# A change to a kernel

A Trainium2 kernel in Tile for eight cores. Each change is traced through the code before it is run; then its result is given, and at the end why.

## The inputs

From the reference program:

~~~python
D_MODEL = 1024
BATCH = 1
SEQ = 256
DEPTH = 1
D_RNN = 1024
RG_BLOCKS = 4
RG_BW = D_RNN // RG_BLOCKS
CONV_W = 4
RG_C = 8.0
N_HEADS = 16
N_KV = 4
HEAD_DIM = 64
HPG = N_HEADS // N_KV
CMP_LEN = 32
CMP_STRIDE = 16
CMP_HID = 256
SEL_LEN = 64
SEL_TOPN = 16
WINDOW = 512
Q_BLK = 64
D_FF = -(-8 * D_MODEL // (3 * 256)) * 256
EPS = 1e-6
FORCE_SCORE = 1e6
Q_W = N_HEADS * HEAD_DIM
KV_W = N_KV * HEAD_DIM
IN_SPLITS = (D_RNN, D_RNN, Q_W, KV_W, KV_W, KV_W, KV_W, KV_W, KV_W, 3 * N_HEADS, 2 * D_MODEL)
D_IN = sum(IN_SPLITS)
kernel_name = "hawk_nsa_parallel_gated_hybrid"
_drawn_inputs = setup_float32
def setup_float32(seed: int = 0) -> dict:
    key = jax.random.key(0)
    ks = jax.random.split(key, 32)
    f32 = jnp.float32
    L = DEPTH
    def nrm(k, shape, fan_in):
        return jax.random.normal(k, shape, f32) * (fan_in ** -0.5)
    a0 = jax.random.uniform(ks[8], (L, D_RNN), f32, 0.9, 0.999)
    return {
        "x": jax.random.normal(ks[0], (BATCH, SEQ, D_MODEL), f32),
        "norm1": 1.0 + 0.02 * jax.random.normal(ks[1], (L, D_MODEL), f32),
        "w_in": nrm(ks[2], (L, D_MODEL, D_IN), D_MODEL),
        "conv_w": nrm(ks[3], (L, CONV_W, D_RNN), CONV_W),
        "conv_b": 0.01 * jax.random.normal(ks[4], (L, D_RNN), f32),
        "rg_wa": nrm(ks[5], (L, RG_BLOCKS, RG_BW, RG_BW), RG_BW),
        "rg_ba": 0.01 * jax.random.normal(ks[6], (L, D_RNN), f32),
        "rg_wi": nrm(ks[7], (L, RG_BLOCKS, RG_BW, RG_BW), RG_BW),
        "rg_bi": 0.01 * jax.random.normal(ks[9], (L, D_RNN), f32),
        "rg_lambda": jnp.log(a0) - jnp.log1p(-a0),
        "q_norm": 1.0 + 0.02 * jax.random.normal(ks[10], (L, HEAD_DIM), f32),
        "k_norm": 1.0 + 0.02 * jax.random.normal(ks[11], (L, 3, HEAD_DIM), f32),
        "cmp_pos_k": 0.02 * jax.random.normal(ks[12], (L, CMP_LEN, HEAD_DIM), f32),
        "cmp_pos_v": 0.02 * jax.random.normal(ks[13], (L, CMP_LEN, HEAD_DIM), f32),
        "cmp_k_w1": nrm(ks[14], (L, CMP_LEN * HEAD_DIM, CMP_HID), CMP_LEN * HEAD_DIM),
        "cmp_k_w2": nrm(ks[15], (L, CMP_HID, HEAD_DIM), CMP_HID),
        "cmp_v_w1": nrm(ks[16], (L, CMP_LEN * HEAD_DIM, CMP_HID), CMP_LEN * HEAD_DIM),
        "cmp_v_w2": nrm(ks[17], (L, CMP_HID, HEAD_DIM), CMP_HID),
        "w_rg_out": nrm(ks[18], (L, D_RNN, D_MODEL), D_RNN),
        "w_nsa_out": nrm(ks[19], (L, Q_W, D_MODEL), Q_W),
        "w_o": nrm(ks[20], (L, D_MODEL, D_MODEL), D_MODEL),
        "norm2": 1.0 + 0.02 * jax.random.normal(ks[21], (L, D_MODEL), f32),
        "w_gate": nrm(ks[22], (L, D_MODEL, D_FF), D_MODEL),
        "w_up": nrm(ks[23], (L, D_MODEL, D_FF), D_MODEL),
        "w_down": nrm(ks[24], (L, D_FF, D_MODEL), D_FF),
    }
def setup_float32(seed=0):
    import zlib
    import numpy as np
    out = dict(_drawn_inputs(seed))
    spreads = {}
    factors = {'norm1': 6.776,
     'conv_b': 7.174,
     'rg_ba': 38.505,
     'rg_bi': 34.521,
     'q_norm': 8.0,
     'k_norm': 8.0,
     'cmp_pos_k': 41.208,
     'cmp_pos_v': 64.0,
     'norm2': 13.037}
    for name, (base, spread) in spreads.items():
        noise = np.random.default_rng([zlib.crc32(name.encode()), seed]).standard_normal(out[name].shape)
        drawn = base * np.exp(spread * noise) if base else spread * noise
        out[name] = __import__('jax').numpy.asarray(drawn.astype(out[name].dtype))
    for name, factor in factors.items():
        out[name] = (out[name] * factor).astype(out[name].dtype)
    return out
def setup_inputs():
    return {k: jnp.asarray(v).astype(jnp.bfloat16) for k, v in setup_float32(0).items()}
~~~

## The kernel

This version passes the check below.

~~~python
import contextlib
import concourse.bass as bass
from concourse import mybir
from concourse.masks import make_identity
F32 = mybir.dt.float32
BF = mybir.dt.bfloat16
ALU = mybir.AluOpType
ACTF = mybir.ActivationFunctionType
AX = mybir.AxisListType
C8 = ("core_a", "core_b", "hbm")
C4 = ("core_a", "core_b")
GROUPS = [list(range(8))]
def input_shard_spec():
    return {
        "conv_w": (None, None, C4),
        "conv_b": (None, C4),
        "rg_wa": (None, C4, None, "hbm"),
        "rg_wi": (None, C4, None, "hbm"),
        "rg_ba": (None, C8),
        "rg_bi": (None, C8),
        "rg_lambda": (None, C8),
        "w_rg_out": (None, C8, None),
        "w_nsa_out": (None, C8, None),
        "w_gate": (None, None, C8),
        "w_up": (None, None, C8),
        "w_down": (None, C8, None),
    }
def kernel(tc, ins, outs):
    nc = tc.nc
    V, S, G, T, SP = nc.vector, nc.scalar, nc.gpsimd, nc.tensor, nc.sync
    x, w_in, out = ins["x"], ins["w_in"][0], outs[0]
    with (
        tc.sbuf_pool(name="cst", bufs=1) as cst,
        tc.sbuf_pool(name="wts", bufs=1) as wts,
        tc.sbuf_pool(name="act", bufs=1) as act,
        tc.sbuf_pool(name="tmp", bufs=2) as tmp,
        tc.psum_pool(name="pa", bufs=2) as pool_a,
        tc.psum_pool(name="pb", bufs=3) as pool_s,
        tc.psum_pool(name="pr", bufs=2) as pool_r,
        tc.psum_pool(name="pc", bufs=1) as pool_c,
        contextlib.ExitStack() as stack,
    ):
        def ps(shape, dt=F32, name="p", tag="a"):
            pool = {"a": pool_a, "s": pool_s, "r": pool_r, "c": pool_c}[tag]
            return pool.tile(shape, dt, name=name, tag=tag)
        order = contextlib.ExitStack()
        order.enter_context(tc.manual_schedule())
        xin = act.tile([128, 2, 1024], BF, name="xin")
        prow1 = cst.tile([8, 128], BF, name="prow1")
        prowA = cst.tile([12, 128], BF, name="prowA")
        prowB = cst.tile([36, 128], BF, name="prowB")
        prow2 = cst.tile([8, 128], BF, name="prow2")
        lamc = cst.tile([128, 1], BF, name="lamc")
        SP.dma_start(out=xin[:, 0], in_=x[0, 0:128])
        S.dma_start(out=xin[:, 1], in_=x[0, 128:256])
        S.dma_start(out=prow1[:], in_=ins["norm1"][0].rearrange("(k p) -> k p", p=128))
        S.dma_start(out=lamc[:], in_=ins["rg_lambda"][0].rearrange("(p o) -> p o", o=1))
        sp_pid = SP.snap(SP.partition_id())
        sp_grp = SP.snap(sp_pid // 2)
        ident = cst.tile([128, 128], BF, name="ident")
        make_identity(nc, ident[:])
        one1 = cst.tile([128, 2], F32, name="one1")
        V.memset(one1[:], 1.0)
        V.memset(prowB[:], 0.0)
        ones = cst.tile([128, 128], BF, name="ones")
        V.memset(ones[:], 1.0)
        wz = cst.tile([128, 512], BF, name="wz")
        V.memset(wz[:], 0.0)
        def preload(func, after, name):
            d = cst.tile([128, 1], F32, name=name)
            S.activation(out=d[:], in_=after, func=func, scale=0.0, bias=1.0)
        def warm(n, tag="r"):
            p = ps([128, 512], name="pwarm", tag=tag)
            for _ in range(n):
                T.matmul(p[:], lhsT=ones[:], rhs=wz[:], start=True, stop=True)
        preload(ACTF.Softplus, one1[:, 0:1], "dm0")
        for dst, src in ((prowA[0:8, :], ins["conv_w"][0].rearrange("w (h p) -> (w h) p", p=128)),
                         (prowA[8:10, :], ins["conv_b"][0].rearrange("(h p) -> h p", p=128)),
                         (prowA[10:11, :], ins["rg_ba"][:, :]), (prowA[11:12, :], ins["rg_bi"][:, :]),
                         (prowB[0:1, 0:64], ins["q_norm"][:, :]), (prowB[0:1, 64:128], ins["q_norm"][:, :]),
                         (prowB[1:2, :], ins["k_norm"][0, 1:3].rearrange("(o a) d -> o (a d)", o=1)),
                         (prowB[2:3, 0:64], ins["k_norm"][:, 0])):
            G.dma_start(out=dst, in_=src)
        wi = w_in.rearrange("(k p) n -> p k n", p=128)
        w_q = wts.tile([128, 8, 128], BF, name="w_q")
        w_nat = wts.tile([128, 8, 304], BF, name="w_nat")
        w_rx = wts.tile([128, 8, 256], BF, name="w_rx")
        w_ry = wts.tile([128, 8, 128], BF, name="w_ry")
        w_kv = wts.tile([128, 8, 3, 64], BF, name="w_kv")
        w_mg = wts.tile([128, 8, 2, 128], BF, name="w_mg")
        KV0 = 3072
        w_c1 = wts.tile([128, 2, 16, 256], BF, name="w_c1")
        w_c2 = wts.tile([128, 2, 2, 64], BF, name="w_c2")
        w_a = wts.tile([128, 2, 2, 128], BF, name="w_a")
        w_ro = wts.tile([128, 1024], BF, name="w_ro")
        w_no = wts.tile([128, 1024], BF, name="w_no")
        SP.dma_start(out=w_q[:], in_=wi[:, :, bass.ds(sp_pid * 128 + 2048, 128)])
        SP.dma_start(out=w_rx[:], in_=wi[:, :, bass.ds(sp_grp * 256, 256)])
        SP.dma_start(out=w_a[:, 0], in_=ins["rg_wa"][0, 0].rearrange("(k p) n -> p k n", p=128))
        SP.dma_start(out=w_a[:, 1], in_=ins["rg_wi"][0, 0].rearrange("(k p) n -> p k n", p=128))
        for dst, src in ((0, 2), (1, 4), (2, 3), (3, 5)):
            SP.dma_start(out=w_nat[:, :, dst * 64:(dst + 1) * 64],
                         in_=wi[:, :, bass.ds(sp_grp * 64 + (KV0 + src * 256), 64)])
        SP.dma_start(out=w_nat[:, :, 256:304], in_=wi[:, :, 4608:4656])
        for m in range(2):
            SP.dma_start(out=w_kv[:, :, m, :], in_=wi[:, :, bass.ds(sp_grp * 64 + (KV0 + m * 256), 64)])
        SP.dma_start(out=w_c1[:, 0], in_=ins["cmp_k_w1"][0].rearrange("(j p) h -> p j h", p=128))
        SP.dma_start(out=w_c2[:, 0], in_=ins["cmp_k_w2"][0].rearrange("(j p) h -> p j h", p=128))
        SP.dma_start(out=w_ry[:], in_=wi[:, :, bass.ds(sp_pid * 128 + 1024, 128)])
        SP.dma_start(out=w_c1[:, 1], in_=ins["cmp_v_w1"][0].rearrange("(j p) h -> p j h", p=128))
        SP.dma_start(out=w_c2[:, 1], in_=ins["cmp_v_w2"][0].rearrange("(j p) h -> p j h", p=128))
        SP.dma_start(out=w_mg[:, :, 0, :], in_=wi[:, :, bass.ds(sp_pid * 128 + 4656, 128)])
        SP.dma_start(out=w_ro[:], in_=ins["w_rg_out"][0])
        SP.dma_start(out=w_mg[:, :, 1, :], in_=wi[:, :, bass.ds(sp_pid * 128 + 5680, 128)])
        SP.dma_start(out=w_no[:], in_=ins["w_nsa_out"][0])
        xown = act.tile([128, 1024], BF, name="xown")
        V.memset(xown[:], 0.0)
        SP.dma_start(out=xown[0:32, :], in_=x[0, bass.ds(sp_pid * 32, 32), :])
        w_o = wts.tile([128, 8, 1024], BF, name="w_o")
        for k in (0, 4):
            SP.dma_start(out=w_o[:, k:k + 4], in_=ins["w_o"][0, k * 128:k * 128 + 512].rearrange("(k p) n -> p k n", p=128))
        w_g = wts.tile([128, 8, 352], BF, name="w_g")
        SP.dma_start(out=w_g[:], in_=ins["w_gate"][0].rearrange("(k p) n -> p k n", p=128))
        w_u = wts.tile([128, 8, 352], BF, name="w_u")
        w_d = wts.tile([128, 3, 1024], BF, name="w_d")
        mhalf = cst.tile([128, 8], F32, name="mhalf")
        V.memset(mhalf[:], -0.5)
        qz = act.tile([128, 4, 256], BF, name="qz")
        V.memset(qz[:], 0.0)
        perm = cst.tile([128, 128], BF, name="perm")
        V.tensor_copy(perm[:, 0:64], ident[:, 64:128])
        V.tensor_copy(perm[:, 64:128], ident[:, 0:64])
        bones = cst.tile([128, 2], BF, name="bones")
        V.memset(bones[:], 0.0)
        V.memset(bones[0:64, 0:1], 1.0)
        V.memset(bones[64:128, 1:2], 1.0)
        mask = cst.tile([128, 128], BF, name="mask")
        V.memset(mask[:], 0.0)
        v_pid = V.snap(V.partition_id())
        v_half = V.snap(v_pid % 2)
        zx = act.tile([128, 2, 260], BF, name="zx")
        V.memset(zx[:, :, 0:3], 0.0)
        cb = ps([128, 512], name="cb", tag="c")
        warm(4)
        par1 = cst.tile([128, 8], F32, name="par1")
        ssx = act.tile([128, 2], F32, name="ssx")
        sq = tmp.tile([128, 1024], BF, name="sq")
        S.activation(out=sq[:], in_=xin[:, 0, :], func=ACTF.Square, accum_out=ssx[:, 0:1])
        pTs = [ps([128, 2, 256], BF, name="pT", tag=t) for t in "sssr"]
        def x_trans(i):
            for k in range(8):
                T.transpose(pTs[k // 2][:, k % 2, i * 128:(i + 1) * 128], xin[:, i, k * 128:(k + 1) * 128], ident[:])
        def pT(k):
            return pTs[k // 2][:, k % 2, :]
        x_trans(0)
        pps1 = ps([128, 8], BF, name="pps1")
        T.transpose(pps1[:], prow1[:], ident[0:8, 0:8])
        x_trans(1)
        sq = tmp.tile([128, 1024], BF, name="sq")
        V.tensor_tensor_reduce(out=sq[:], in0=xin[:, 1, :], in1=xin[:, 1, :], scale=1.0, scalar=0.0,
                               op0=ALU.mult, op1=ALU.add, accum_out=ssx[:, 1:2])
        V.tensor_copy(par1[:], pps1[:])
        V.tensor_scalar(out=ssx[:], in0=ssx[:], scalar1=1.0 / 1024, scalar2=1e-6, op0=ALU.mult, op1=ALU.add)
        rsx = act.tile([128, 2], F32, name="rsx")
        G.tensor_tensor(out=rsx[:], in0=ssx[:], in1=mhalf[:, 0:2], op=ALU.pow)
        eqk = act.tile([128, 2], F32, name="eqk")
        V.tensor_scalar(out=eqk[:], in0=ssx[:], scalar1=1e-6, scalar2=None, op0=ALU.mult)
        hT = act.tile([128, 8, 256], BF, name="hT")
        def projT(w, name, tag="a", p=None, ks=range(8)):
            if p is None:
                p = ps([128, 256], name=name, tag=tag)
            for k in ks:
                T.matmul(p[:], lhsT=w(k), rhs=hT[:, k, :], start=(k == 0), stop=(k == 7))
            return p
        sp = cst.tile([128, 1], F32, name="sp")
        S.activation(out=sp[:], in_=lamc[:], func=ACTF.Softplus, scale=-1.0)
        pq = ps([128, 256], name="pq")
        for a in range(4):
            S.activation(out=hT[:, a, :], in_=pT(a), func=ACTF.Copy, scale=par1[:, a:a + 1])
            V.tensor_scalar(out=hT[:, a + 4, :], in0=pT(a + 4), scalar1=par1[:, a + 4:a + 5], scalar2=None, op0=ALU.mult)
            for k in (a, a + 4):
                T.matmul(pq[:], lhsT=w_q[:, k, :], rhs=hT[:, k, :], start=(k == 0), stop=(k == 7))
        sp4 = cst.tile([128, 2], F32, name="sp4")
        hrs = act.tile([128, 2], F32, name="hrs")
        dg = act.tile([128, 2, 2, 128], BF, name="dg")
        Rb = act.tile([128, 256], F32, name="Rb")
        parA = cst.tile([128, 12], F32, name="parA")
        parB = cst.tile([128, 36], F32, name="parB")
        gk = cst.tile([128, 2], F32, name="gk")
        hb = cst.tile([128, 2], F32, name="hb")
        cdiag = cst.tile([128, 8, 128], BF, name="cdiag")
        ident2 = cst.tile([128, 32], BF, name="ident2")
        g2h = cst.tile([128, 8], F32, name="g2h")
        cmask = cst.tile([128, 2, 15], BF, name="cmask")
        cval = cst.tile([128, 2], F32, name="cval")
        gtv = act.tile([128, 2, 2], F32, name="gtv")
        posb = cst.tile([128, 32], BF, name="posb")
        kcT = act.tile([128, 15], BF, name="kcT")
        vc = act.tile([128, 64], BF, name="vc")
        pcT = act.tile([128, 4, 128], BF, name="pcT")
        pcn = act.tile([128, 4, 16], BF, name="pcn")
        blk = act.tile([128, 2, 16, 15], BF, name="blk")
        G.affine_select(out=mask[:], in_=mask[:], compare_op=ALU.is_ge, fill=-1e30, base=0,
                        pattern=[[-1, 128]], channel_multiplier=1)
        pA, pB, pR = cb[:, 208:220], cb[:, 220:256], cb[:, 256:512]
        def params_a():
            T.matmul(pA, lhsT=prowA[:], rhs=ident[0:12, 0:12], start=True, stop=True)
            V.tensor_copy(parA[:], pA)
            V.tensor_scalar(out=sp4[:, 0:1], in0=sp[:], scalar1=4.0, scalar2=None, op0=ALU.mult)
            V.tensor_scalar(out=sp4[:, 1:2], in0=sp[:], scalar1=-4.0, scalar2=None, op0=ALU.mult)
            V.tensor_scalar(out=hb[:], in0=parA[:, 10:12], scalar1=0.5, scalar2=None, op0=ALU.mult)
        def params_b():
            T.matmul(pB, lhsT=prowB[:], rhs=ident[0:36, 0:36], start=True, stop=True)
        def params_b2():
            V.tensor_copy(parB[:], pB)
            V.tensor_copy(posb[:], pB[:, 4:36])
            V.tensor_scalar(out=gk[:, 0:1], in0=parB[:, 0:1], scalar1=parB[:, 1:2], scalar2=0.125, op0=ALU.mult, op1=ALU.mult)
            V.tensor_scalar(out=gk[:, 1:2], in0=parB[:, 0:1], scalar1=parB[:, 2:3], scalar2=0.125, op0=ALU.mult, op1=ALU.mult)
        def params_2():
            T.matmul(cb[:, 200:208], lhsT=prow2[:], rhs=ident[0:8, 0:8], start=True, stop=True)
            V.tensor_scalar(out=g2h[:], in0=cb[:, 200:208], scalar1=0.5, scalar2=None, op0=ALU.mult)
        def diag_r():
            for i in range(2):
                V.tensor_scalar(out=dg[:, 0, i, :], in0=ident[:], scalar1=rsx[:, i:i + 1], scalar2=None, op0=ALU.mult)
            for i in range(2):
                V.scalar_tensor_tensor(out=dg[:, 1, i, :], in0=ident[:], scalar=rsx[:, i:i + 1], in1=dg[:, 0, i, :],
                                       op0=ALU.mult, op1=ALU.subtract)
        def bcast_r():
            for l in range(2):
                T.matmul(pR, lhsT=ones[:], rhs=dg[:, l].rearrange("p a b -> p (a b)"), start=(l == 0), stop=(l == 1))
            S.copy(Rb[:], pR)
        qsq = act.tile([128, 256], BF, name="qsq")
        def q_ev():
            V.tensor_copy(qz[0:64, 0, :], pq[0:64, :])
            V.tensor_copy(qz[64:128, 3, :], pq[64:128, :])
        rq = act.tile([128, 2, 2], F32, name="rq")
        rq0 = act.tile([128, 4], F32, name="rq0")
        pqss = []
        def q_swap():
            pqs = ps([128, 256], name="pqs", tag="s")
            T.matmul(pqs[:], lhsT=perm[:], rhs=qz[:, 0, :], start=True, stop=False)
            T.matmul(pqs[:], lhsT=perm[:], rhs=qz[:, 3, :], start=False, stop=True)
            pqss.append(pqs)
        def q_rms():
            prq = ps([128, 4], name="prq", tag="s")
            for i in range(2):
                T.matmul(prq[:, 2 * i:2 * i + 2], lhsT=qsq[:, i * 128:(i + 1) * 128], rhs=bones[:], start=True, stop=True)
            for i in range(2):
                V.tensor_scalar(out=rq0[:, 2 * i:2 * i + 2], in0=prq[:, 2 * i:2 * i + 2], scalar1=1.0 / 64,
                                scalar2=eqk[:, i:i + 1], op0=ALU.mult, op1=ALU.add)
        kT = act.tile([128, 256], BF, name="kT")
        vN = act.tile([128, 2, 128], BF, name="vN")
        gth = act.tile([128, 2, 48], F32, name="gth")
        ssk = act.tile([128, 4], F32, name="ssk")
        rk = act.tile([128, 4], F32, name="rk")
        gt = act.tile([128, 2, 3, 2], F32, name="gt")
        pns = []
        def nat(i):
            p = ps([128, 304], name="pnat", tag="s")
            for k in range(8):
                T.matmul(p[:], lhsT=hT[:, k, i * 128:(i + 1) * 128], rhs=w_nat[:, k, :], start=(k == 0), stop=(k == 7))
            pns.append(p)
        def nat_ev(i):
            p = pns[i]
            kk = tmp.tile([128, 128], F32, name="kk")
            V.tensor_copy(kk[:], p[:, 0:128])
            for a in range(2):
                sk = tmp.tile([128, 64], BF, name="sk")
                V.tensor_tensor_reduce(out=sk[:], in0=kk[:, a * 64:(a + 1) * 64], in1=kk[:, a * 64:(a + 1) * 64], scale=1.0, scalar=0.0,
                                       op0=ALU.mult, op1=ALU.add, accum_out=ssk[:, 2 * i + a:2 * i + a + 1])
            kks.append(kk)
            V.tensor_scalar(out=ssk[:, 2 * i:2 * i + 2], in0=ssk[:, 2 * i:2 * i + 2], scalar1=1.0 / 64,
                            scalar2=eqk[:, i:i + 1], op0=ALU.mult, op1=ALU.add)
            if i == 0:
                V.tensor_scalar(out=vN[:, i, :], in0=p[:, 128:256], scalar1=rsx[:, i:i + 1], scalar2=None, op0=ALU.mult)
        def nat_g(i):
            S.activation(out=gth[:, i, :], in_=pns[i][:, 256:304], func=ACTF.Tanh, scale=hrs[:, i:i + 1])
            if i == 1:
                S.activation(out=vN[:, i, :], in_=pns[i][:, 128:256], func=ACTF.Copy, scale=rsx[:, i:i + 1])
        kks = []
        kns = []
        def k_norm(i):
            kn = tmp.tile([128, 128], BF, name="kn")
            for a in range(2):
                V.tensor_scalar(out=kn[:, a * 64:(a + 1) * 64], in0=kks[i][:, a * 64:(a + 1) * 64],
                                scalar1=rk[:, 2 * i + a:2 * i + a + 1], scalar2=None, op0=ALU.mult)
            kns.append(kn)
        def k_trans():
            pk = ps([128, 256], BF, name="pk", tag="s")
            for i in range(2):
                T.transpose(pk[:, i * 128:(i + 1) * 128], kns[i][:], ident[:])
            V.tensor_scalar(out=kT[:], in0=pk[:], scalar1=gk[:, 0:1], scalar2=None, op0=ALU.mult)
        def gates():
            for i in range(2):
                V.tensor_scalar(out=gt[:, i], in0=gth[:, i, :].rearrange("p (b h) -> p b h", b=3)[:, :, bass.ds(v_pid * 2, 2)],
                                scalar1=0.5, scalar2=0.5, op0=ALU.mult, op1=ALU.add)
            V.tensor_tensor(out=gtv[:], in0=gt[:, :, 0, :], in1=cval[:].unsqueeze(2).to_broadcast([128, 2, 2]), op=ALU.mult)
        sums = act.tile([128, 2, 4], F32, name="sums")
        mx = act.tile([128, 2, 4], F32, name="mx")
        nb = act.tile([128, 2, 4], F32, name="nb")
        P0 = act.tile([128, 4, 128], BF, name="P0")
        P1 = act.tile([128, 4, 256], BF, name="P1")
        rs = act.tile([128, 2, 4], F32, name="rs")
        PT0 = act.tile([128, 4, 128], BF, name="PT0")
        PT1 = act.tile([128, 4, 2, 128], BF, name="PT1")
        sps = []
        def scores0():
            s0 = ps([128, 4, 128], name="s0", tag="s")
            sps.append(s0)
            for c in range(4):
                T.matmul(s0[:, c, :], lhsT=qz[:, c, 0:128], rhs=kT[:, 0:128], start=True, stop=False)
                T.matmul(s0[:, c, :], lhsT=ident[:], rhs=mask[:], start=False, stop=True)
        def scores1(h):
            s = ps([128, 2, 256], name="s1", tag="s")
            sps.append(s)
            for a in range(2):
                T.matmul(s[:, a, :], lhsT=qz[:, 2 * h + a, 128:256], rhs=kT[:], start=True, stop=False)
                T.matmul(s[:, a, 128:256], lhsT=ident[:], rhs=mask[:], start=False, stop=True)
        def smax(i, h):
            V.reduce_max(out=mx[:, i, 2 * h:2 * h + (4 if i == 0 else 2)], in_=sps[i + h][:], axis=AX.X)
            if i == 0:
                V.scalar_tensor_tensor(out=nb[:, 0].rearrange("p (h a) -> p h a", h=2), in0=mx[:, 0].rearrange("p (h a) -> p h a", h=2),
                                       scalar=-1.0, in1=rq[:, 0, :].unsqueeze(2).to_broadcast([128, 2, 2]), op0=ALU.mult, op1=ALU.mult)
            else:
                V.tensor_scalar(out=nb[:, 1, 2 * h:2 * h + 2], in0=mx[:, 1, 2 * h:2 * h + 2], scalar1=rq[:, 1, h:h + 1],
                                scalar2=-1.0, op0=ALU.mult, op1=ALU.mult)
        def sexp(i, c):
            h, a = c // 2, c % 2
            src = sps[0][:, c, :] if i == 0 else sps[1 + h][:, a, :]
            dst = P0[:, c, :] if i == 0 else P1[:, c, :]
            S.activation(out=dst, in_=src, func=ACTF.Exp, scale=rq[:, i, h:h + 1], bias=nb[:, i, c:c + 1],
                         accum_out=sums[:, i, c:c + 1])
        def prs(i, h):
            hs_ = (0, 1) if i == 0 else (h,)
            c0, c1 = 2 * hs_[0], 2 * hs_[-1] + 2
            V.reciprocal(rs[:, i, c0:c1], sums[:, i, c0:c1])
        def pscale(i, cs, E):
            P = P0 if i == 0 else P1
            for c in cs:
                E.tensor_scalar(out=P[:, c, :], in0=P[:, c, :], scalar1=rs[:, i, c:c + 1],
                                scalar2=gt[:, i, 1 + c % 2, c // 2:c // 2 + 1], op0=ALU.mult, op1=ALU.mult)
        pts = {}
        def ptrans(i, h):
            if i == 0:
                pt = ps([128, 4, 128], BF, name="pt0", tag="s")
                for c in range(4):
                    T.transpose(pt[:, c, :], P0[:, c, :], ident[:])
            else:
                pt = ps([128, 2, 2, 128], BF, name="pt1", tag="s")
                for a in range(2):
                    for b in range(2):
                        T.transpose(pt[:, a, b, :], P1[:, 2 * h + a, b * 128:(b + 1) * 128], ident[:])
            pts[i, h] = pt
        def ptev(i, h, E):
            dst = PT0[:] if i == 0 else PT1[:, 2 * h:2 * h + 2]
            (E.copy if E is S else E.tensor_copy)(dst, pts[i, h][:])
        xr = act.tile([128, 2, 256], BF, name="xr")
        thg = act.tile([128, 2, 256], F32, name="thg")
        av = act.tile([128, 256], F32, name="av")
        tl = act.tile([128, 256], F32, name="tl")
        a2 = act.tile([128, 256], F32, name="a2")
        m2 = act.tile([128, 256], F32, name="m2")
        u = act.tile([128, 256], F32, name="u")
        hs = act.tile([128, 256], F32, name="hs")
        zy = act.tile([128, 256], F32, name="zy")
        y2 = act.tile([128, 256], F32, name="y2")
        ua = act.tile([128, 256], BF, name="ua")
        rxs = []
        def rg_x(hf):
            p = projT(lambda k: w_rx[:, k, hf * 128:(hf + 1) * 128], "prx", tag="ar"[hf])
            rxs.append(p)
        def rg_zx(hf):
            p = rxs[hf]
            V.tensor_tensor(out=zx[:, hf, 3:259], in0=p[:], in1=Rb[:], op=ALU.mult)
        def rg_conv(hf):
            pc = ps([128, 256], name="pc", tag="ra"[hf])
            for j in range(4):
                T.matmul(pc[:], lhsT=cdiag[:, 2 * j + hf, :], rhs=zx[:, hf, j:j + 256], start=(j == 0), stop=(j == 3))
            V.tensor_scalar(out=xr[:, hf, :], in0=pc[:], scalar1=parA[:, 8 + hf:9 + hf], scalar2=None, op0=ALU.add)
        def rg_gate(m):
            p = ps([128, 256], name="pg", tag="r")
            for k in range(2):
                T.matmul(p[:], lhsT=w_a[:, m, k, :], rhs=xr[:, k, :], start=(k == 0), stop=(k == 1))
            S.activation(out=thg[:, m, :], in_=p[:], func=ACTF.Tanh, scale=0.5, bias=hb[:, m:m + 1])
        def rg_a1():
            S.activation(out=av[:], in_=thg[:, 0, :], func=ACTF.Exp, scale=sp4[:, 1:2], bias=sp4[:, 1:2])
            S.activation(out=tl[:], in_=thg[:, 0, :], func=ACTF.Tanh, scale=sp4[:, 0:1], bias=sp4[:, 0:1])
        def rg_a2():
            V.tensor_tensor(out=a2[:], in0=av[:], in1=av[:], op=ALU.mult)
        def rg_a3():
            V.scalar_tensor_tensor(out=m2[:], in0=a2[:], scalar=1.0, in1=tl[:], op0=ALU.add, op1=ALU.mult)
        def rg_ui():
            V.scalar_tensor_tensor(out=u[:], in0=thg[:, 1, :], scalar=1.0,
                                   in1=xr[:, bass.ds(v_half, 1), :].rearrange("p o t -> p (o t)"), op0=ALU.add, op1=ALU.mult)
        def rg_sqrt():
            S.activation(out=m2[:], in_=m2[:], func=ACTF.Sqrt)
            preload(ACTF.Exp, m2[:, 1:2], "dm2")
        def rg_scan():
            G.memset(m2[:, 0:1], 1.0)
            G.tensor_tensor(out=u[:], in0=u[:], in1=m2[:], op=ALU.mult)
        def rg_hs():
            V.tensor_tensor_scan(out=hs[:], data0=av[:], data1=u[:], initial=0.0, op0=ALU.mult, op1=ALU.add)
        SQC = 0.044715 ** 0.5
        GC = 0.7978845608028654
        def rg_y(ks):
            p = projT(lambda k: w_ry[:, k, :], "pry", tag="r", p=rxs[2] if len(rxs) > 2 else None, ks=ks)
            if len(rxs) < 3:
                rxs.append(p)
        def rg_y1():
            V.tensor_tensor(out=zy[:], in0=rxs[2][:], in1=Rb[:], op=ALU.mult)
            S.activation(out=y2[:], in_=zy[:], func=ACTF.Square, scale=SQC)
        def rg_y1b():
            V.scalar_tensor_tensor(out=y2[:], in0=y2[:], scalar=1.0, in1=zy[:], op0=ALU.add, op1=ALU.mult)
        def rg_y2():
            S.activation(out=y2[:], in_=y2[:], func=ACTF.Tanh, scale=GC)
        def rg_y3():
            V.scalar_tensor_tensor(out=zy[:], in0=y2[:], scalar=1.0, in1=zy[:], op0=ALU.add, op1=ALU.mult)
        def rg_u():
            V.scalar_tensor_tensor(out=ua[:], in0=zy[:], scalar=0.25, in1=hs[:], op0=ALU.mult, op1=ALU.mult)
        def out_proj(w, act_in, dst, tags):
            for n2 in range(4):
                p = ps([128, 2, 256], name="po", tag=tags[n2])
                for n in range(2):
                    T.matmul(p[:, n, :], lhsT=w[:, (2 * n2 + n) * 128:(2 * n2 + n + 1) * 128], rhs=act_in, start=True, stop=True)
                if n2 % 2 == 0:
                    V.tensor_copy(dst[:, 2 * n2:2 * n2 + 2, :], p[:])
                else:
                    S.copy(dst[:, 2 * n2:2 * n2 + 2, :], p[:])
        ya = act.tile([128, 8, 256], BF, name="ya")
        ya_r = act.tile([128, 8, 8, 32], BF, name="ya_r")
        yb = act.tile([128, 8, 256], BF, name="yb")
        yb_r = act.tile([128, 8, 8, 32], BF, name="yb_r")
        hps = [cb[:, 0:30].rearrange("p (c n) -> p c n", c=2)]
        pc2 = cb[:, 64:128]
        pkt = cb[0:64, 160:175]
        sc = cb[:, 256:316].rearrange("p (a b c) -> p a b c", a=2, b=2)
        hid2 = act.tile([128, 2, 2, 15], F32, name="hid2")
        hidb = act.tile([128, 2, 2, 15], BF, name="hidb")
        kcs = act.tile([128, 64], BF, name="kcs")
        kch = act.tile([128, 64], F32, name="kch")
        kcn = act.tile([128, 64], BF, name="kcn")
        ssc = act.tile([128, 2], F32, name="ssc")
        e4 = act.tile([128, 4, 15], F32, name="e4")
        st4 = act.tile([128, 4], F32, name="st4")
        st5 = act.tile([128, 4], F32, name="st5")
        def strided(ap, hf):
            a0 = ap[:, hf:hf + 1]
            return bass.AP(a0.tensor, a0.offset, [list(a0.ap[0]), [2, 16], [16, 15]])
        cps = []
        def cmp_z(m):
            p = projT(lambda k: w_kv[:, k, m:m + 2].rearrange("p a b -> p (a b)"), "pkc")
            cps.append(p)
        def cmp_blk(m):
            for hf in range(2):
                p = cps[(m + hf) % 2]
                r = slice(64 * hf, 64 * hf + 64)
                V.tensor_tensor(out=blk[r, m], in0=strided(p[r, :], hf), in1=strided(Rb[r, :], hf), op=ALU.mult)
        def cmp_pos(m, cs=(0, 1)):
            if m == 1:
                hps.append(ps([128, 2, 15], name="hidv", tag="r"))
            for c in cs:
                for j in range(16):
                    T.matmul(hps[m][:, c, :], lhsT=w_c1[:, m, j, c * 128:(c + 1) * 128],
                             rhs=posb[:, 16 * m + j:16 * m + j + 1].to_broadcast([128, 15]), start=(c == 0 and j == 0), stop=False)
        def cmp_hid(m):
            for c in range(2):
                for j in range(16):
                    T.matmul(hps[m][:, c, :], lhsT=w_c1[:, m, j, c * 128:(c + 1) * 128], rhs=blk[:, m, j, :],
                             start=False, stop=(c == 1 and j == 15))
        def cmp_g1(m):
            S.activation(out=hid2[:, m], in_=hps[m][:] if m else hps[m], func=ACTF.Square, scale=SQC)
        def cmp_g2(m):
            V.scalar_tensor_tensor(out=hid2[:, m], in0=hid2[:, m], scalar=1.0, in1=hps[m][:] if m else hps[m], op0=ALU.add, op1=ALU.mult)
        def cmp_g3(m):
            S.activation(out=hid2[:, m], in_=hid2[:, m], func=ACTF.Tanh, scale=GC)
        def cmp_g4(m):
            V.scalar_tensor_tensor(out=hidb[:, m], in0=hid2[:, m], scalar=1.0, in1=hps[m][:] if m else hps[m], op0=ALU.add, op1=ALU.mult)
        def cmp_w2(m):
            dst = pc2[0:15, :] if m == 0 else ps([128, 64], name="pvc", tag="r")[0:15, :]
            for c in range(2):
                T.matmul(dst, lhsT=hidb[:, m, c, :], rhs=w_c2[:, m, c, :], start=(c == 0), stop=(c == 1))
            if m == 1:
                vcs.append(dst)
        vcs = []
        def cmp_vc():
            V.tensor_scalar(out=vc[0:15, :], in0=vcs[0], scalar1=0.5, scalar2=None, op0=ALU.mult)
        def cmp_kn():
            V.tensor_scalar(out=kch[0:15, :], in0=pc2[0:15, :], scalar1=0.5, scalar2=None, op0=ALU.mult)
            V.tensor_tensor_reduce(out=kcs[0:15, :], in0=kch[0:15, :], in1=kch[0:15, :], scale=1.0, scalar=0.0,
                                   op0=ALU.mult, op1=ALU.add, accum_out=ssc[0:15, 0:1])
            V.tensor_scalar(out=ssc[0:15, 0:1], in0=ssc[0:15, 0:1], scalar1=1.0 / 64, scalar2=1e-6, op0=ALU.mult, op1=ALU.add)
            G.tensor_tensor(out=ssc[0:15, 1:2], in0=ssc[0:15, 0:1], in1=mhalf[0:15, 0:1], op=ALU.pow)
        def cmp_kn2():
            V.tensor_scalar(out=kcn[0:15, :], in0=kch[0:15, :], scalar1=ssc[0:15, 1:2], scalar2=None, op0=ALU.mult)
        def cmp_s():
            T.matmul(pkt, lhsT=kcn[0:15, :], rhs=ident[0:15, 0:15], start=True, stop=True)
        def cmp_s2():
            V.tensor_scalar(out=kcT[0:64, :], in0=pkt, scalar1=gk[0:64, 1:2], scalar2=None, op0=ALU.mult)
            for i in range(2):
                for h in range(2):
                    T.matmul(sc[:, i, h, :], lhsT=qz[:, 2 * h, i * 128:(i + 1) * 128], rhs=kcT[:], start=True, stop=False)
                    T.matmul(sc[:, i, h, :], lhsT=ident[:], rhs=cmask[:, i, :], start=False, stop=True)
        def bc15(a):
            return a.unsqueeze(2).to_broadcast([128, 4, 15])
        def cmp_m1():
            V.tensor_tensor(out=e4[:], in0=sc.rearrange("p a b c -> p (a b) c"), in1=bc15(rq[:].rearrange("p a b -> p (a b)")), op=ALU.mult)
        def cmp_m2():
            V.reduce_max(out=st4[:], in_=e4[:], axis=AX.X)
        def cmp_m3():
            V.tensor_tensor(out=e4[:], in0=e4[:], in1=bc15(st4[:]), op=ALU.subtract)
            S.activation(out=e4[:], in_=e4[:], func=ACTF.Exp)
        def cmp_m4():
            V.reduce_sum(out=st5[:], in_=e4[:], axis=AX.X)
        def cmp_m5():
            V.tensor_tensor(out=e4[:], in0=e4[:], in1=bc15(gtv[:].rearrange("p i h -> p (i h)")), op=ALU.mult)
            V.reciprocal(st5[:], st5[:])
        def cmp_m6():
            V.tensor_tensor(out=pcn[:, :, 0:15], in0=e4[:], in1=bc15(st5[:]), op=ALU.mult)
        def cmp_pt():
            pct = ps([16, 4, 128], name="pct", tag="s")
            for c in range(4):
                T.matmul(pct[:, c, :], lhsT=pcn[:, c, :], rhs=ident[:], start=True, stop=True)
            V.tensor_copy(pcT[0:16, 0:2], pct[:, 0:2])
            S.copy(pcT[0:16, 2:4], pct[:, 2:4])
        oT = act.tile([128, 256], BF, name="oT")
        ovs = []
        def pv_main():
            po = ps([128, 2, 128], name="pov")
            ovs.append(po)
            rr = [slice(64 * h, 64 * h + 64) for h in range(2)]
            for h in range(2):
                for a in range(2):
                    T.matmul(po[rr[h], 0, :], lhsT=vN[:, 0, a * 64:(a + 1) * 64], rhs=PT0[:, 2 * h + a, :], start=(a == 0), stop=False)
            for h in range(2):
                for a in range(2):
                    for b in range(2):
                        T.matmul(po[rr[h], 1, :], lhsT=vN[:, b, a * 64:(a + 1) * 64], rhs=PT1[:, 2 * h + a, b, :], start=False, stop=False)
            for i in range(2):
                for h in range(2):
                    T.matmul(po[rr[h], i, :], lhsT=vc[:], rhs=pcT[:, 2 * i + h, :], start=False, stop=(i == 1))
            V.tensor_copy(oT[:], po[:].rearrange("p a b -> p (a b)"))
        mgz = act.tile([128, 2, 256], F32, name="mgz")
        mgt = act.tile([128, 2, 256], BF, name="mgt")
        mg_r = act.tile([128, 8, 2, 32], BF, name="mg_r")
        def mg(m, ks=range(8)):
            p = projT(lambda k: w_mg[:, k, m, :], "pmg", p=pmgs[m] if len(pmgs) > m else None, ks=ks)
            if len(pmgs) <= m:
                pmgs.append(p)
        pmgs = []
        def mg_ev(m):
            V.tensor_tensor(out=mgz[:, m, :], in0=pmgs[m][:], in1=Rb[:], op=ALU.mult)
            S.activation(out=mgt[:, m, :], in_=mgz[:, m, :], func=ACTF.Tanh, scale=0.5)
        h2r = act.tile([128, 8, 8, 32], BF, name="h2r")
        Rn = act.tile([128, 8, 32], F32, name="Rn")
        x1c = act.tile([128, 8, 32], BF, name="x1c")
        yd_r = [act.tile([128, 8, 128], BF, name=f"yd_r{i}") for i in range(2)]
        fr = [act.tile([128, 8, 128], BF, name=f"fr{i}") for i in range(2)]
        dsts = [ya_r, mg_r, yb_r, h2r, Rn, x1c, *yd_r, *fr]
        cc = stack.enter_context(tc.collective(replica_groups=GROUPS, shared_outs=[d[:] for d in dsts], sems=len(dsts)))
        def xchg(dst, src, **pat):
            sem = cc.sems[[d is dst for d in dsts].index(True)]
            inc = cc.remote_dma_broadcast_einops(dst[:], src, remote_sem=sem, **pat)
            cc.wait_inc(sem, inc, acquire=[dst[:]])
        S.activation(out=qsq[:], in_=pq[:], func=ACTF.Square)
        diag_r()
        params_a()
        rg_x(0)
        bcast_r()
        rg_x(1)
        q_ev()
        q_swap()
        for r in (0, 2, 4, 6):
            S.activation(out=cdiag[:, r, :], in_=ident[:], func=ACTF.Copy, scale=parA[:, r:r + 1])
        rg_zx(0)
        for r in (1, 3, 5, 7):
            V.tensor_scalar(out=cdiag[:, r, :], in0=ident[:], scalar1=parA[:, r:r + 1], scalar2=None, op0=ALU.mult)
        rg_zx(1)
        for dst, src in ((prowB[4:20, :], ins["cmp_pos_k"][0].rearrange("(j l) d -> j (l d)", l=2)),
                         (prowB[20:36, :], ins["cmp_pos_v"][0].rearrange("(j l) d -> j (l d)", l=2)),
                         (prow2[:], ins["norm2"][0].rearrange("(k p) -> k p", p=128))):
            G.dma_start(out=dst, in_=src)
        G.memset(kcT[:], 0.0)
        G.memset(vc[:], 0.0)
        G.memset(pcT[:], 0.0)
        G.memset(pcn[:], 0.0)
        G.memset(cmask[:], 0.0)
        G.memset(cval[:], 1.0)
        for i in range(2):
            G.affine_select(out=cmask[:, i, :], in_=cmask[:, i, :], compare_op=ALU.is_ge, fill=-1e30,
                            base=128 * i - 31, pattern=[[-16, 15]], channel_multiplier=1)
            G.affine_select(out=cmask[:, i, :], in_=cmask[:, i, :], compare_op=ALU.is_ge, fill=0.0,
                            base=128 * i - 31, pattern=[[0, 15]], channel_multiplier=1)
            G.affine_select(out=cval[:, i:i + 1], in_=cval[:, i:i + 1], compare_op=ALU.is_ge, fill=0.0,
                            base=128 * i - 31, pattern=[[0, 1]], channel_multiplier=1)
        G.tensor_scalar(out=ident2[:], in0=ident[:, 0:32], scalar1=2.0, scalar2=None, op0=ALU.mult)
        preload(ACTF.Exp, sp[:], "dm1")
        rg_conv(0)
        rg_conv(1)
        V.tensor_copy(qz[64:128, 1, :], pqss[0][64:128, :])
        S.copy(qz[0:64, 2, :], pqss[0][0:64, :])
        q_rms()
        nat(0)
        rg_gate(0)
        rg_gate(1)
        nat(1)
        params_b()
        rg_a1()
        V.tensor_scalar(out=hrs[:], in0=rsx[:], scalar1=0.5, scalar2=None, op0=ALU.mult)
        G.tensor_tensor(out=rq[:].rearrange("p a b -> p (a b)"), in0=rq0[:], in1=mhalf[:, 0:4], op=ALU.pow)
        G.tensor_copy(w_kv[:, :, 2, :], w_kv[:, :, 0, :])
        nat_ev(0)
        G.tensor_tensor(out=rk[:, 0:2], in0=ssk[:, 0:2], in1=mhalf[:, 0:2], op=ALU.pow)
        rg_ui()
        rg_a2()
        nat_ev(1)
        G.tensor_tensor(out=rk[:, 2:4], in0=ssk[:, 2:4], in1=mhalf[:, 0:2], op=ALU.pow)
        nat_g(0)
        nat_g(1)
        params_b2()
        k_norm(0)
        k_norm(1)
        rg_a3()
        rg_sqrt()
        cmp_z(0)
        cmp_z(1)
        k_trans()
        cmp_pos(0, (0,))
        scores0()
        cmp_pos(0, (1,))
        cmp_blk(0)
        rg_scan()
        smax(0, 0)
        sexp(0, 0)
        cmp_hid(0)
        cmp_g1(0)
        sexp(0, 1)
        cmp_blk(1)
        scores1(0)
        cmp_g2(0)
        cmp_g3(0)
        sexp(0, 2)
        sexp(0, 3)
        gates()
        scores1(1)
        cmp_g4(0)
        smax(1, 0)
        rg_y((0, 1, 2))
        cmp_w2(0)
        sexp(1, 0)
        sexp(1, 1)
        prs(0, 0)
        pscale(0, (0,), G)
        cmp_kn()
        pscale(0, (1, 2, 3), G)
        smax(1, 1)
        cmp_pos(1)
        cmp_hid(1)
        sexp(1, 2)
        cmp_g1(1)
        sexp(1, 3)
        cmp_kn2()
        cmp_s()
        rg_y((3, 4))
        prs(1, 0)
        pscale(1, (0,), V)
        cmp_s2()
        cmp_g2(1)
        cmp_g3(1)
        pscale(1, (1,), V)
        cmp_m1()
        prs(1, 1)
        cmp_m2()
        cmp_g4(1)
        cmp_m3()
        ptrans(0, 0)
        ptrans(1, 0)
        cmp_w2(1)
        rg_y((5, 6, 7))
        pscale(1, (2, 3), V)
        cmp_m4()
        ptev(0, 0, S)
        cmp_m5()
        cmp_vc()
        cmp_m6()
        ptev(1, 0, S)
        ptrans(1, 1)
        cmp_pt()
        ptev(1, 1, S)
        rg_y1()
        rg_hs()
        params_2()
        rg_y1b()
        rg_y2()
        pv_main()
        rg_y3()
        rg_u()
        out_proj(w_no, oT[:], yb, "rsrs")
        xchg(yb_r, yb[:].rearrange("p n (s t) -> p n s t", s=8), rearrange="R p n S t -> S p R n t")
        out_proj(w_ro, ua[:], ya, "rrss")
        xchg(ya_r, ya[:].rearrange("p n (s t) -> p n s t", s=8), rearrange="R p n S t -> S p R n t")
        mg(0)
        mg_ev(0)
        mg(1)
        mg_ev(1)
        xchg(mg_r, mgt[:].rearrange("p m (s t) -> p m s t", s=8), rearrange="R p m S t -> S p R m t")
        S.copy(w_u[0:1, 0, 0:1], ya[0:1, 7, 255:256])
        SP.dma_start(out=w_u[:], in_=ins["w_up"][0].rearrange("(k p) n -> p k n", p=128))
        SP.dma_start(out=w_d[:, 0:2, :], in_=ins["w_down"][0, 0:256].rearrange("(k p) n -> p k n", p=128))
        SP.dma_start(out=w_d[0:96, 2, :], in_=ins["w_down"][0, 256:352])
        def sum8(src, tag):
            p = ps([128, 256], name="psum8", tag=tag)
            for r in range(8):
                T.matmul(p[:], lhsT=ident[:], rhs=src[:, r].rearrange("p a b -> p (a b)"), start=(r == 0), stop=(r == 7))
            return p
        preload(ACTF.Sqrt, mgt[:, 1, 255:256], "dm3")
        order.close()
        order.enter_context(tc.manual_schedule(engines={mybir.EngineType.PE}))
        t1 = act.tile([128, 8, 32], F32, name="t1")
        t2 = act.tile([128, 8, 32], F32, name="t2")
        tT = act.tile([128, 8, 32], BF, name="tT")
        px1 = ps([128, 8, 32], name="px1", tag="s")
        for n in range(8):
            T.matmul(px1[:, n, :], lhsT=xown[:, n * 128:(n + 1) * 128], rhs=ident2[:], start=(n == 0), stop=False)
        warm(2)
        p2 = sum8(yb_r, "a")
        V.scalar_tensor_tensor(out=t2[:], in0=mg_r[:, :, 1, :], scalar=1.0, in1=p2[:].rearrange("p (a b) -> p a b", a=8),
                               op0=ALU.add, op1=ALU.mult)
        p = sum8(ya_r, "a")
        V.scalar_tensor_tensor(out=t1[:], in0=mg_r[:, :, 0, :], scalar=1.0, in1=p[:].rearrange("p (a b) -> p a b", a=8),
                               op0=ALU.add, op1=ALU.mult)
        V.tensor_tensor(out=tT[:], in0=t1[:], in1=t2[:], op=ALU.add)
        warm(3)
        for k in range(8):
            for n in range(8):
                T.matmul(px1[:, n, :], lhsT=w_o[:, k, n * 128:(n + 1) * 128], rhs=tT[:, k, :], start=False, stop=(k == 7 and n == 7))
        warm(4)
        h2 = act.tile([128, 8, 32], BF, name="h2")
        V.tensor_tensor(out=h2[:], in0=px1[:], in1=g2h[:].unsqueeze(2).to_broadcast([128, 8, 32]), op=ALU.mult)
        xchg(h2r, h2[:], repeat="R p k t -> S p k R t")
        x1q = act.tile([128, 8, 32], BF, name="x1q")
        S.activation(out=x1q[:], in_=px1[:], func=ACTF.Square, scale=0.5)
        pn2 = ps([128, 32], name="pn2", tag="a")
        for k in range(8):
            T.matmul(pn2[:], lhsT=ones[:], rhs=x1q[:, k, :], start=(k == 0), stop=(k == 7))
        warm(8)
        r2 = act.tile([128, 2, 32], F32, name="r2")
        V.tensor_scalar(out=r2[:, 0, :], in0=pn2[:], scalar1=1.0 / 1024, scalar2=1e-6, op0=ALU.mult, op1=ALU.add)
        S.activation(out=r2[:, 0, :], in_=r2[:, 0, :], func=ACTF.Sqrt)
        preload(ACTF.Silu, r2[:, 0, 0:1], "dm4")
        V.reciprocal(r2[:, 1, :], r2[:, 0, :])
        xchg(Rn, r2[:, 1, :], repeat="R p t -> S p R t")
        x1b = act.tile([128, 8, 32], BF, name="x1b")
        V.tensor_scalar(out=x1b[:], in0=px1[:], scalar1=0.5, scalar2=None, op0=ALU.mult)
        xchg(x1c, x1b[:], rearrange="R p S t -> S p R t")
        ff = act.tile([128, 3, 256], BF, name="ff")
        Rf = Rn[:].rearrange("p a b -> p (a b)")
        for f in range(3):
            m = 128 if f < 2 else 96
            pg = ps([128, 256], name="pgt", tag="a")
            pu = ps([128, 256], name="put", tag="r")
            for w, pp in ((w_g, pg), (w_u, pu)):
                for k in range(8):
                    T.matmul(pp[0:m, :], lhsT=w[:, k, f * 128:f * 128 + m], rhs=h2r[:, k].rearrange("p a b -> p (a b)"),
                             start=(k == 0), stop=(k == 7))
            sg = tmp.tile([128, 256], F32, name="sg")
            su = tmp.tile([128, 256], F32, name="su")
            V.tensor_tensor(out=sg[0:m, :], in0=pg[0:m, :], in1=Rf[0:m, :], op=ALU.mult)
            S.activation(out=sg[0:m, :], in_=sg[0:m, :], func=ACTF.Silu)
            V.tensor_tensor(out=su[0:m, :], in0=sg[0:m, :], in1=Rf[0:m, :], op=ALU.mult)
            V.tensor_tensor(out=ff[0:m, f, :], in0=su[0:m, :], in1=pu[0:m, :], op=ALU.mult)
        yd = [act.tile([128, 1024], BF, name=f"yd{i}") for i in range(2)]
        fo = [act.tile([128, 128], BF, name=f"fo{i}") for i in range(2)]
        pdn = [[ps([128, 512], name="pdn", tag=t) for t in tt] for tt in ("ss", "sc")]
        def down(i, n, fs):
            for f in fs:
                m = 128 if f < 2 else 96
                T.matmul(pdn[i][n][:], lhsT=ff[0:m, f, i * 128:(i + 1) * 128], rhs=w_d[0:m, f, n * 512:(n + 1) * 512],
                         start=(f == 0), stop=(f == 2))
        down(0, 0, (0, 1))
        down(0, 1, (0, 1))
        for i in range(2):
            down(i, 0, (2,) if i == 0 else (0, 1, 2))
            down(i, 1, (2,) if i == 0 else (0, 1, 2))
            V.tensor_copy(yd[i][:, 0:512], pdn[i][0][:])
            S.copy(yd[i][:, 512:1024], pdn[i][1][:])
            xchg(yd_r[i], yd[i][:].rearrange("p (s c) -> p s c", s=8), rearrange="R p S c -> S p R c")
        warm(3)
        for i in range(2):
            pf = ps([128, 128], name="pf", tag="a")
            T.matmul(pf[:], lhsT=x1c[:].rearrange("p a b -> p (a b)")[:, i * 128:(i + 1) * 128], rhs=ident[:],
                     start=True, stop=False)
            for r in range(8):
                T.matmul(pf[:], lhsT=ident[:], rhs=yd_r[i][:, r, :], start=False, stop=(r == 7))
            V.tensor_copy(fo[i][:], pf[:])
            xchg(fr[i], fo[i][:], repeat="R p c -> S p R c")
            (SP if i == 0 else S).dma_start(out=out[0, i * 128:(i + 1) * 128, :], in_=fr[i][:].rearrange("p a b -> p (a b)"))
        order.close()
~~~

## The check

Each version is built for the chip and then run in the instruction-level simulator with its race detector on. The run must end, and the outputs must be finite and agree with the reference within bounds. A version can fail by a data race, a semaphore race, a deadlock, NaN or inf, wrong values, a read of memory that it has not written, or a refusal by the build. The simulator fills memory that was never written with NaN and refuses most reads of bytes that still belong to an earlier tile. Tile gives a tile its slot at its first write; tiles of one tag take their slots in the order in which the code first writes them, while other ready work may be reordered; a deadlock over slots is found when the kernel is built.

## Change 1, to the kernel above

~~~diff
--- before.py
+++ after.py
@@ -120,7 +120,7 @@
         for k in (0, 4):
             SP.dma_start(out=w_o[:, k:k + 4], in_=ins["w_o"][0, k * 128:k * 128 + 512].rearrange("(k p) n -> p k n", p=128))
         w_g = wts.tile([128, 8, 352], BF, name="w_g")
-        SP.dma_start(out=w_g[:], in_=ins["w_gate"][0].rearrange("(k p) n -> p k n", p=128))
+        SP.dma_start(out=w_g[:, 0:4], in_=ins["w_gate"][0, 0:512].rearrange("(k p) n -> p k n", p=128))
         w_u = wts.tile([128, 8, 352], BF, name="w_u")
         w_d = wts.tile([128, 3, 1024], BF, name="w_d")
         mhalf = cst.tile([128, 8], F32, name="mhalf")
@@ -517,16 +517,24 @@
         def cmp_m6():
             V.tensor_tensor(out=pcn[:, :, 0:15], in0=e4[:], in1=bc15(st5[:]), op=ALU.mult)
         def cmp_pt():
-            pct = ps([16, 4, 128], name="pct", tag="s")
-            for c in range(4):
-                T.matmul(pct[:, c, :], lhsT=pcn[:, c, :], rhs=ident[:], start=True, stop=True)
-            V.tensor_copy(pcT[0:16, 0:2], pct[:, 0:2])
-            S.copy(pcT[0:16, 2:4], pct[:, 2:4])
+            for i, E in enumerate((V.tensor_copy, S.copy)):
+                pct = ps([16, 2, 128], name="pct", tag="sr"[i])
+                for h in range(2):
+                    T.matmul(pct[:, h, :], lhsT=pcn[:, 2 * i + h, :], rhs=ident[:], start=True, stop=True)
+                E(pcT[0:16, 2 * i:2 * i + 2], pct[:])
         oT = act.tile([128, 256], BF, name="oT")
         ovs = []
         def pv_main():
             po = ps([128, 2, 128], name="pov")
             ovs.append(po)
+            pv_pt(po)
+        def pv_c():
+            po = ovs[0]
+            for i in range(2):
+                for h in range(2):
+                    T.matmul(po[64 * h:64 * h + 64, i, :], lhsT=vc[:], rhs=pcT[:, 2 * i + h, :], start=False, stop=(i == 1))
+            V.tensor_copy(oT[:], po[:].rearrange("p a b -> p (a b)"))
+        def pv_pt(po):
             rr = [slice(64 * h, 64 * h + 64) for h in range(2)]
             for h in range(2):
                 for a in range(2):
@@ -535,10 +543,6 @@
                 for a in range(2):
                     for b in range(2):
                         T.matmul(po[rr[h], 1, :], lhsT=vN[:, b, a * 64:(a + 1) * 64], rhs=PT1[:, 2 * h + a, b, :], start=False, stop=False)
-            for i in range(2):
-                for h in range(2):
-                    T.matmul(po[rr[h], i, :], lhsT=vc[:], rhs=pcT[:, 2 * i + h, :], start=False, stop=(i == 1))
-            V.tensor_copy(oT[:], po[:].rearrange("p a b -> p (a b)"))
         mgz = act.tile([128, 2, 256], F32, name="mgz")
         mgt = act.tile([128, 2, 256], BF, name="mgt")
         mg_r = act.tile([128, 8, 2, 32], BF, name="mg_r")
@@ -629,6 +633,7 @@
         cmp_pos(0, (1,))
         cmp_blk(0)
         rg_scan()
+        gates()
         smax(0, 0)
         sexp(0, 0)
         cmp_hid(0)
@@ -640,43 +645,42 @@
         cmp_g3(0)
         sexp(0, 2)
         sexp(0, 3)
-        gates()
         scores1(1)
+        smax(1, 0)
         cmp_g4(0)
-        smax(1, 0)
         rg_y((0, 1, 2))
         cmp_w2(0)
         sexp(1, 0)
         sexp(1, 1)
+        smax(1, 1)
+        cmp_kn()
         prs(0, 0)
-        pscale(0, (0,), G)
-        cmp_kn()
-        pscale(0, (1, 2, 3), G)
-        smax(1, 1)
+        pscale(0, (0, 1, 2, 3), G)
         cmp_pos(1)
         cmp_hid(1)
+        rg_hs()
         sexp(1, 2)
         cmp_g1(1)
         sexp(1, 3)
+        prs(1, 0)
+        rg_y((3, 4, 5, 6, 7))
         cmp_kn2()
         cmp_s()
-        rg_y((3, 4))
-        prs(1, 0)
         pscale(1, (0,), V)
         cmp_s2()
         cmp_g2(1)
         cmp_g3(1)
         pscale(1, (1,), V)
+        prs(1, 1)
         cmp_m1()
-        prs(1, 1)
+        pscale(1, (2,), V)
         cmp_m2()
         cmp_g4(1)
         cmp_m3()
         ptrans(0, 0)
         ptrans(1, 0)
         cmp_w2(1)
-        rg_y((5, 6, 7))
-        pscale(1, (2, 3), V)
+        pscale(1, (3,), V)
         cmp_m4()
         ptev(0, 0, S)
         cmp_m5()
@@ -684,29 +688,30 @@
         cmp_m6()
         ptev(1, 0, S)
         ptrans(1, 1)
-        cmp_pt()
         ptev(1, 1, S)
         rg_y1()
-        rg_hs()
-        params_2()
+        mg(0, (0, 1, 2))
+        pv_main()
+        cmp_pt()
+        mg(0, (3, 4))
+        pv_c()
         rg_y1b()
         rg_y2()
-        pv_main()
+        params_2()
+        mg(0, (5, 6, 7))
         rg_y3()
         rg_u()
         out_proj(w_no, oT[:], yb, "rsrs")
         xchg(yb_r, yb[:].rearrange("p n (s t) -> p n s t", s=8), rearrange="R p n S t -> S p R n t")
+        mg_ev(0)
         out_proj(w_ro, ua[:], ya, "rrss")
         xchg(ya_r, ya[:].rearrange("p n (s t) -> p n s t", s=8), rearrange="R p n S t -> S p R n t")
-        mg(0)
-        mg_ev(0)
         mg(1)
         mg_ev(1)
         xchg(mg_r, mgt[:].rearrange("p m (s t) -> p m s t", s=8), rearrange="R p m S t -> S p R m t")
-        S.copy(w_u[0:1, 0, 0:1], ya[0:1, 7, 255:256])
+        S.copy(w_g[0:1, 4, 0:1], mgt[0:1, 1, 255:256])
+        SP.dma_start(out=w_g[:, 4:8], in_=ins["w_gate"][0, 512:1024].rearrange("(k p) n -> p k n", p=128))
         SP.dma_start(out=w_u[:], in_=ins["w_up"][0].rearrange("(k p) n -> p k n", p=128))
-        SP.dma_start(out=w_d[:, 0:2, :], in_=ins["w_down"][0, 0:256].rearrange("(k p) n -> p k n", p=128))
-        SP.dma_start(out=w_d[0:96, 2, :], in_=ins["w_down"][0, 256:352])
         def sum8(src, tag):
             p = ps([128, 256], name="psum8", tag=tag)
             for r in range(8):
@@ -737,12 +742,15 @@
         h2 = act.tile([128, 8, 32], BF, name="h2")
         V.tensor_tensor(out=h2[:], in0=px1[:], in1=g2h[:].unsqueeze(2).to_broadcast([128, 8, 32]), op=ALU.mult)
         xchg(h2r, h2[:], repeat="R p k t -> S p k R t")
+        S.copy(w_d[0:1, 0, 0:1], h2[0:1, 7, 31:32])
+        SP.dma_start(out=w_d[:, 0:2, :], in_=ins["w_down"][0, 0:256].rearrange("(k p) n -> p k n", p=128))
+        SP.dma_start(out=w_d[0:96, 2, :], in_=ins["w_down"][0, 256:352])
         x1q = act.tile([128, 8, 32], BF, name="x1q")
         S.activation(out=x1q[:], in_=px1[:], func=ACTF.Square, scale=0.5)
         pn2 = ps([128, 32], name="pn2", tag="a")
         for k in range(8):
             T.matmul(pn2[:], lhsT=ones[:], rhs=x1q[:, k, :], start=(k == 0), stop=(k == 7))
-        warm(8)
+        warm(6)
         r2 = act.tile([128, 2, 32], F32, name="r2")
         V.tensor_scalar(out=r2[:, 0, :], in0=pn2[:], scalar1=1.0 / 1024, scalar2=1e-6, op0=ALU.mult, op1=ALU.add)
         S.activation(out=r2[:, 0, :], in_=r2[:, 0, :], func=ACTF.Sqrt)
~~~

### Trace

1. The hunks in order.
 - `w_g` load: only `w_g[:, 0:4]` from rows 0:512.
 - `cmp_pt`: two `pct` tiles `[16, 2, 128]`, tags s and r, instead of one on tag s.
 - `pv_main` split: `pv_pt` for P·V, `pv_c` for the compressed part and the `oT` copy.
 - Schedule: `gates`, `smax(1, 0)`, `smax(1, 1)`, `prs`, `pscale`, `rg_hs` and the `rg_y` pieces move.
 - Tail of that list: `mg(0)` is cut into (0,1,2), (3,4), (5,6,7) around `pv_main`, `cmp_pt` and `pv_c` (tag a); `params_2` is later (bank `cb`); `mg_ev(0)` is earlier.
 - Weights: a stub copy plus a DMA for `w_g[:, 4:8]`; the stub on `w_u` is gone; the `w_d` loads move after `h2` with a stub copy.
 - `warm(8)` becomes `warm(6)`.

2. Does `w_g` end up fully written? The first DMA covers k = 0..3 from rows 0:512, the second k = 4..7 from `512:1024`, each `[128, 4, 352]`. Row k*128+p lands in `[p, k]` as before. `S.copy(w_g[0:1, 4, 0:1], mgt[0:1, 1, 255:256])` writes one BF element on partition 0, which the second DMA overwrites. Tile tracks that WAW pair, and the copy's source comes from `mg_ev(1)`, earlier in program order. The first reader is the FFN loop, after both loads. Closed.

3. Does `w_d` have bytes under each read? `w_d[:, 0:2, :]` and `w_d[0:96, 2, :]` are both still loaded, and `down` reads `[0:m, f]` with m = 96 at f = 2. The stub reads `h2[0:1, 7, 31:32]`, written by the preceding V multiply. The exchange also only reads `h2`. Can the SP queue stall in a ring? The `w_d[:, 0:2, :]` load waits on S, which waits on `h2`; `h2` needs `w_o` and the exchanges, none of which needs `w_d`. `w_u` without its stub is a first write, with no dependency to lose. Closed.

4. Tag a, two slots. `pkc0` and `pkc1` are last read in `cmp_blk(1)`. The next first writes are `pmg0` at `mg(0, (0, 1, 2))`, then `pov`, then `pmg1`. `pmg0` and `pov` take the two freed slots. `pmg1` is written at `mg(1)`: by then `pov` has been released by the `oT` copy in `pv_c`, and `pmg0` is read by `mg_ev(0)`, placed before `out_proj(w_ro, ...)`. No instruction ahead of those readers on V waits on `mg(1)`. The following `sum8` tiles find both slots free. Closed.

5. Does cutting `mg(0)` spoil its sum? The first call finds `pmgs` empty and allocates; the later calls pass `pmgs[0]`. `start` is true only at k = 0, `stop` only at k = 7, and the parts give k 0..2, 3..4, 5..7. Between them PE writes `pov`, the two `pct` tiles and `cb`, all other live tiles in other banks. The Trainium skill's PSUM page limits a first matmul's clear to its own 2 KiB bank, so the partial sum survives.

6. Does the split `pov` accumulate rightly? With i = 0, h = 0 and 1, a = 0 start the two 64-partition halves. For column block 1 all matmuls have `start=False`: the bits were cleared by the starts, so the first overwrites and the later ones add. `pv_c` adds `vc`·`pcT` with `start=False` onto set bits in both blocks. No new start reaches that bank in between, and the `oT` copy follows the last add. Closed.

7. `cmp_pt`. For i = 0, columns c = 0, 1 go to an s tile, copied by V into `pcT[0:16, 0:2]`; for i = 1, c = 2, 3 go to an r tile, copied by S into `pcT[0:16, 2:4]`. Shapes are `[16, 2, 128]` on both sides. `pcn` column 15 was zeroed by `G.memset(pcn[:], 0.0)`, and rows 16 up of `pcT` were zeroed too. The two `start=True` matmuls per bank each write disjoint columns and never accumulate. V and S now read different banks. Closed.

8. Tag s, three slots: `s0`, `s1`, `s1`, then `pt0` after `s0`'s exps, `pt1` after `sexp(1, 1)`, the second `pt1` after `sexp(1, 3)`. `pct` needs `pt0` read by `ptev(0, 0, S)`, which is ahead of every wait on `pct`. `out_proj` on "rsrs" takes the slots of the `pt1` tiles, both copied by S before. No ring.

9. Tag r, two slots: `pry` from `rg_y((0, 1, 2))`, then `hidv` from `cmp_pos(1)`. `pvc` is written in `cmp_w2(1)`: `pry` lives until `rg_y1`, so is `hidv` free? `cmp_g4(1)`, its last reader, precedes `cmp_w2(1)`, whose matmuls need `hidb` anyway. The r-tagged `pct` follows: `pvc` is read by `cmp_vc` and `pry` by `rg_y1`, both on V before V's own `pct` copy. `out_proj` then finds one slot from each. Closed.

10. Engine order rings around the moved calls.
 - V at the end runs `zy`, `pct` copy, `oT` copy, `rg_y1b`. PE runs `mg` part, `pv_pt`, both `pct` groups, `mg` part, `pv_c`. S runs `ptev(1, 1)`, Square, `pct` copy, Tanh. Each wait points backward in program order.
 - Earlier, `smax(1, 1)` waits on `scores1(1)`, already called, and `sps[2]` exists.
 - `prs(0, 0)` waits on `sexp(0, 3)`. On G the pow of `cmp_kn` precedes `pscale(0, ...)`, and its inputs come from V before `prs(0, 0)`.
 - `rg_hs` waits on G's `u` product, issued in `rg_scan` well before. None waits forward.

11. Moved reads. `gates` now runs before `smax(0, 0)`; it reads `gth`, written by `nat_g(0)` and `nat_g(1)`, and `cval`, finished on G much earlier. `prs(1, 1)` follows `sexp(1, 3)` in the text. `pscale(1, (2,))` and `(3,)` precede `ptrans(1, 1)`; c = 0 and 1 precede `ptrans(1, 0)`. `rg_u` reads `hs` and `zy`, both written. Nothing is read before its write.

12. `params_2` in `cb`. Its start clears bits across the bank, but the last group there, `sc`, was finished and read in `cmp_m1`. `g2h` is written before `h2` uses it. The pending `mg(0)` group is elsewhere. Closed.

13. `warm(6)`: the `pwarm` output is never read, so the count changes only time.

14. Weighing: the riskiest new access is the r-tagged `pct` written while `pry` and `pvc` hold the two banks. It closes on `V.tensor_scalar(out=vc[0:15, :], in0=vcs[0], ...)` and on `rg_y1`'s read, both ahead of it on V. The long-open `pmg0` group is closed by its own bank. No fault was met, so the forecast is that the version runs to the end with matching values.

Verdict before the run: it passes the check (chance of passing: 92 in 100).

### Result

The version passed the check.

## Why change 1 passed

A near version deadlocked:

~~~text
concourse.bass_interp.DeadlockException: Deadlock detected!
Tile pct_797 (needed by I-798, InstMatmult from kernel.py::523) is waiting for a slot of tag 'a' of pool 'pa' (bufs=2); all of that tag's slots are held by pmg_776, pov_780.
If the tiles on a line above must be live at the same time, raise bufs= for their tag or give some of them another tag.
Core 0, ins I-799, InstMatmult from kernel.py::523 deadlocked waiting for instruction I-798, InstMatmult from kernel.py::523 to start in instruction I-799
Core 0, ins I-800, InstTensorCopy from kernel.py::524 deadlocked waiting for instruction I-798, InstMatmult from kernel.py::523 to complete in instruction I-800
[cut]
~~~

From that version to this one:

~~~diff
--- before.py
+++ after.py
@@ -519,5 +519,5 @@
         def cmp_pt():
             for i, E in enumerate((V.tensor_copy, S.copy)):
-                pct = ps([16, 2, 128], name="pct", tag="sa"[i])
+                pct = ps([16, 2, 128], name="pct", tag="sr"[i])
                 for h in range(2):
                     T.matmul(pct[:, h, :], lhsT=pcn[:, 2 * i + h, :], rhs=ident[:], start=True, stop=True)
~~~

The riskiest access is the second `pct` of `cmp_pt`, first written while `pmg` from `mg(0, (0, 1, 2))` and `pov` from `pv_main` are both unfinished. `pmg` is completed only by `mg(0, (5, 6, 7))` and read in `mg_ev(0)`; `pov` is read by the `oT` copy in `pv_c`. Both come after `cmp_pt`, and `pv_c` needs the `pcT` that `cmp_pt` fills. Tag a has two slots (`pool_a`, `bufs=2`), so both are held.

The line that keeps it right is `pct = ps([16, 2, 128], name="pct", tag="sr"[i])`. Its second tile takes a tag r slot. The earlier r tiles end in reads already issued: `hidv` in `cmp_g4(1)`, `pvc` in `cmp_vc`, `pry` in `rg_y1`.

The near version has `"sa"[i]`. Its message says `pct_797` waits for tag 'a' of pool 'pa' (bufs=2), held by `pmg_776` and `pov_780`: the two tiles above, whose release lies behind the waiting matmul. The deciding rule, that a tile holds its slot until its last access, is shown by that message and the code.

On a chip. No chip run of this version is shown, and a pass in the simulator leaves that open.

The trace in hindsight. The forecast was right. Steps 4, 7 and 9 carry it: step 4 puts `pmg0` and `pov` in both slots of tag a, and step 9 finds a tag r slot free for the second `pct`.

Step 8's "`pct` needs `pt0` read by `ptev(0, 0, S)`" holds: tag s has three slots and its last tiles up to there come in the order `pk`, `s0`, `s1`, `s1`, `pt0`, `pt1`, `pt1`, `pct`, so `pct` needs one of `pt0`, `pt1`, `pt1` released, and S reads `pt0` first of these three. The step's list starts after `pk`, harmlessly.

Step 10's "Each wait points backward in program order" is what the pass settles for this version.

To carry over. When a PSUM tile's accumulation is split around other work, count the tiles of its tag still open at each new first write, and if they hold all of that tag's slots, check that the last reader of at least one of them does not depend on that write.
